# A change to a kernel

A Trainium2 kernel in raw Bass. Each change is traced through the code before it is run; then its result is given, and at the end why.

## The inputs

From the reference program:

~~~python
D_MODEL = 2048
BATCH = 1
SEQ = 256
DEPTH = 1
MIX_WIDTH = D_MODEL
MLA_WIDTH = D_MODEL // 2
HGRN_WIDTH = MIX_WIDTH - MLA_WIDTH
MLA_HEADS = 8
MLA_V_DIM = MLA_WIDTH // MLA_HEADS
MLA_NOPE_DIM = 128
MLA_ROPE_DIM = 64
MLA_Q_RANK = D_MODEL // 4
MLA_KV_RANK = D_MODEL // 8
ROPE_BASE = 10000.0
Q_BLOCK = 128
HGRN_HEADS = 8
HGRN_KEY_DIM = 128
HGRN_VAL_DIM = HGRN_WIDTH // HGRN_HEADS
HGRN_QK_WIDTH = HGRN_HEADS * HGRN_KEY_DIM
HGRN_CHUNK = 64
D_FF = 4 * D_MODEL
NORM_EPS = 1e-6
N_MOD = 6
IN_WIDTH = MLA_Q_RANK + MLA_KV_RANK + MLA_ROPE_DIM + 3 * HGRN_QK_WIDTH + 2 * HGRN_WIDTH
GRID_W = 64
WIN_R = 8
WIN_C = 16
ATTN_HEADS = 8
HEAD_DIM = 128
D_ATTN = ATTN_HEADS * HEAD_DIM
D_CONV = D_MODEL // 2
CONV_WIDTH = 31
CONV_PAD = CONV_WIDTH // 2
D_FF_2 = -(-8 * D_MODEL // (3 * 256)) * 256
EPS = 1e-6
IN_SPLITS = [D_ATTN, D_ATTN, D_ATTN, D_CONV, D_CONV, D_MODEL, D_MODEL]
N_IN = sum(IN_SPLITS)
_drawn_inputs = setup_inputs
def setup_inputs(seed=0):
    out = dict(first_inputs(seed))
    for name, value in second_inputs(seed + 1).items():
        if name != "x":
            out[name + "_2"] = value
    return out
def setup_inputs(seed=0):
    import zlib
    import numpy as np
    out = dict(_drawn_inputs(seed))
    spreads = {}
    factors = {'post_mix_g': 2.77,
     'pre_mlp_g': 2.831,
     'post_mlp_g': 2.819,
     'q_norm_g': 8.0,
     'kv_norm_g': 5.683,
     'hgrn_norm_g': 12.739,
     'hgrn_lb_logits_fwd': 3.093,
     'hgrn_lb_logits_bwd': 3.414,
     'rpb_2': 2.677,
     'conv_ln_b_2': 3.74,
     'b_dw_2': 2.782}
    for name, (base, spread) in spreads.items():
        noise = np.random.default_rng([zlib.crc32(name.encode()), seed]).standard_normal(out[name].shape)
        drawn = base * np.exp(spread * noise) if base else spread * noise
        out[name] = __import__('jax').numpy.asarray(drawn.astype(out[name].dtype))
    for name, factor in factors.items():
        out[name] = (out[name] * factor).astype(out[name].dtype)
    return out
~~~

## The kernel

This version passes the check below. Parts that the changes do not touch are left out, as marked.

~~~python
from contextlib import ExitStack
import numpy as np
import concourse.bass as bass
from concourse import mybir
F32 = mybir.dt.float32
F32R = mybir.dt.float32r
I32 = mybir.dt.int32
U8 = mybir.dt.uint8
ALU = mybir.AluOpType
ACT = mybir.ActivationFunctionType
AX = mybir.AxisListType
P = 128
T = 256
D = 2048
DT = D // P
HEADS = 8
KT = 4
CW = 256
NK = 2
NW = 512
SLOTS = 4
# ... lines 22 to 25 left out
EPS = 1e-6
Q_RANK, KV_RANK, ROPE = 512, 256, 64
D_FF, D_FF2 = 8192, 5632
N_MOD = 6
# ... lines 30 to 34 left out
PAD = TAPS // 2
LEVELS = [1, 2, 4, 8, 16, 32, 64]
N_STEPS = 2 * len(LEVELS)
ROUND_TAPS = 10, 4, 17
# ... lines 39 to 50 left out
C_IDENT, C_FLIP, C_RT, C_WIN, C_FREQ, C_HEAD = 0, 128, 256, 320, 384, 385
# ... lines 52 to 56 left out
    half = ROPE // 2
# ... lines 58 to 71 left out
        later, earlier = blocks[:, 1].ravel()[None], blocks[:, 0].ravel()[None]
# ... lines 73 to 81 left out
    def __init__(self, w, act, row_tile=0, row_tiles=DT, col0=0, width=CW, tiles=(0, P), out=None,
                 kind="plain", step=CW, tmp=None):
        self.w, self.act, self.row_tile, self.row_tiles = w, act, row_tile, row_tiles
        self.col0, self.width, self.tiles, self.out, self.kind = col0, width, tiles, out, kind
        self.step, self.tmp = step, tmp
        self.by_token = kind.startswith("tokens")
        depth = NK if self.by_token else KT
        self.chunks = [(k, min(depth, row_tiles - k)) for k in range(0, row_tiles, depth)]
class Phase:
    def __init__(self, name, iters, body, side=(), outer=False):
        self.name, self.iters, self.body, self.side = name, iters, body, list(side)
        self.chunks = [(b, k0, kn) for b, (lin, _, _) in enumerate(body) for k0, kn in lin.chunks]
        if outer:
            self.chunks.sort(key=lambda c: c[1])
        self.n_chunks = len(self.chunks)
        self.n_panels = len(body)
        self.slot_uses = [sum(j % SLOTS == s for j in range(self.n_chunks)) for s in range(SLOTS)]
# ... lines 99 to 101 left out
    pieces = 0
    for ph in phases:
        ph.piece0 = pieces
# ... lines 105 to 107 left out
    chunks, uses, panels, extras, halves = 0, list(uses), 0, 0, 0
    last = [None] * SLOTS
    for ph in phases:
        ph.chunk0, ph.use0, ph.panel0, ph.extra0, ph.half0 = chunks, list(uses), panels, extras, halves
        ph.last_before = list(last)
        for s in range(SLOTS):
            uses[s] += ph.slot_uses[s] * ph.iters
        ph.n_extra = sum(EXTRA[lin.kind] for lin, _, _ in ph.body)
# ... lines 116 to 123 left out
def build(nc, d, out):
    ctx = ExitStack()
    with ctx:
# ... lines 127 to 144 left out
        x_tok = place("x_tok", [P, 2, D], F32)
        acts_at = at[0]
        acts = place("acts", [P, DT, 2, T], F32R)
# ... lines 148 to 154 left out
        mods = place("mods", [P, N_MOD * DT], F32)
        gains = place("gains", [P, DT], F32)
        lb = place("lb", [P, 4, HEADS], F32)
        ring = place("ring", [P, 4, T], F32)
# ... lines 159 to 162 left out
        square = ring[:, 0:2, :].rearrange("p k t -> p (k t)")
        gate_col = place("gate_col", [P, DT], F32)
        lat_root = place("lat_root", [P, 2, 2], F32)
        y_sums = place("y_sums", [P, 2, D // NW], F32)
        x_sums = place("x_sums", [P, 2, D // NW], F32)
        y_root = place("y_root", [P, 2], F32)
        x_root = place("x_root", [P, 2], F32)
        big = at[0]
        size_tile = T * 4
        ps = ctx.enter_context(nc.psum_tensor("ps", [P, 8, 512], F32))
        ident = consts[:, C_IDENT:C_IDENT + P]
        v_rows = place("v_rows", [P, V_TILES, P], F32, big + 2 * D * 4)
        masks_i = place("masks_i", [P, 2 * len(LEVELS) * P // 2], I32, big + (2 * D + V_TILES * P) * 4)
        xh_0 = place("xh_0", [P, 2, D], F32, big + 24 * size_tile)
        x_turned = place("x_turned", [P, DT, T], F32, big + 48 * size_tile)
# ... lines 178 to 205 left out
        y_1 = place("y_1", [P, 2, D], F32, acts_at)
        xh_1 = place("xh_1", [P, 2, D], F32, big)
        row_1 = place("row_1", [P, D], F32, big + 16 * size_tile)
        ff_half = D_FF // 2 // P
        ff1 = place("ff1", [P, ff_half, 2, T], F32R, big)
        y_2 = place("y_2", [P, 2, D], F32, big + 2 * ff_half * size_tile)
        row_2 = place("row_2", [P, D], F32, big + (2 * ff_half + DT + 4) * size_tile)
# ... lines 213 to 229 left out
        y_4 = place("y_4", [P, 2, D], F32, acts_at)
# ... lines 231 to 247 left out
        w_or = lin(d["w_out"][0], acts[:, HEADS:], row_tile=HEADS, row_tiles=HEADS, width=NW, step=NW,
                   kind="tokens_add")
# ... lines 250 to 254 left out
        att_o = lin(d["w_attn_o_2"][0], heads_2, row_tiles=8, out=gate2[:, 0:16, :], kind="gated", tmp=tmp2)
        conv_o = lin(d["w_conv_o_2"][0], acts[:, 8:16], row_tiles=8, out=gate2[:, 0:16, :],
                     kind="gated_add", tmp=tmp2)
        out_2 = lin(d["w_out_2"][0], acts, width=NW, step=NW, kind="tokens")
# ... lines 259 to 262 left out
        phases = plan([
            Phase("in_s", 1, [(in_q, 0, 0), (in_kv, 0, 0), (l_v, 0, 0)], outer=True),
            Phase("in_v", 1, [(l_v, 1, 0)], sides(gate_a[0:6], range(1, 7))),
            Phase("uq", 1, [(uq, i, 0) for i in range(HEADS)], sides(gate_a[6:12], range(1, 7))),
            Phase("ukv", 1, [(ukv, i, 0) for i in range(HEADS)], sides(gate_a[12:15], (1, 3, 5))),
            Phase("in_f", 1, [(x, i, 0) for x in (l_f, l_b, l_q) for i in range(4)],
# ... lines 269 to 287 left out
        by_name = {ph.name: ph for ph in phases}
        landed = [sem(f"landed{s}") for s in range(SLOTS)]
        hi_ready = sem("hi_ready")
        lo_ready = sem("lo_ready")
        chunk_used = sem("chunk_used")
        half_ready = sem("half_ready")
        summed = sem("summed")
# ... lines 295 to 301 left out
        def chunk_seq(ph, it, j):
            return ph.chunk0 + it * ph.n_chunks + j
# ... lines 304 to 310 left out
        def panel_seq(ph, it, b):
            return ph.panel0 + it * ph.n_panels + b
# ... lines 313 to 327 left out
        def bank_pair(ph, b):
            return (ph.panel0 + b) % 2
        def summed_all(name):
            ph = by_name[name]
            return ph.panel0 + ph.n_panels * ph.iters
# ... lines 333 to 340 left out
            def __init__(self, sem_, base=0):
                self.sem, self.base = sem_, base
# ... lines 343 to 347 left out
        def count(name, steps):
            if name not in shared:
                shared[name] = [sem(name), 0]
            c = Count(*shared[name])
            shared[name][1] += steps
            return c
        class Split:
            def __init__(self, src, tiles, dst):
                self.src, self.tiles, self.dst = src, tiles, dst
                self.hi = count("split_hi", tiles // 2)
                self.lo = count("split_lo", tiles // 2)
        class Attention:
            def __init__(self, v, v_tok, prob, prob_t, dst, scale, bias=None, lag=1):
                self.dst = dst
                self.lag = lag
                self.v, self.v_tok, self.prob, self.prob_t = v, v_tok, prob, prob_t
                self.scale, self.bias = scale, bias
                self.v_turned = count("att_v_turned", UNITS)
                self.v_moved = count("att_v_moved", 4)
                self.scores = count("att_scores", UNITS)
                self.biased = count("att_biased", UNITS if bias is not None else 0)
                self.maxed = count("att_maxed", 2 * UNITS)
                self.exped = count("att_exped", UNITS)
                self.inverted = count("att_inverted", UNITS)
                self.normed = count("att_normed", UNITS)
                self.turned = count("att_turned", UNITS)
                self.moved = count("att_moved", UNITS)
                self.out = count("att_out", HEADS)
# ... lines 376 to 404 stand in the diff
        s_merged = Split(gate2, DT, acts)
# ... lines 406 to 411 stand in the diff
        const_set, cols_turned, cols_moved, x_parked = map(
            sem, ("const_set", "cols_turned", "cols_moved", "x_parked"))
        x_loads = sem("x_loads")
# ... lines 415 to 437 left out
        def _(sp):
# ... lines 439 to 487 left out
            for ph in phases[1:]:
                for j in range(ph.n_chunks):
# ... lines 490 to 492 left out
                    if ph.name == "w_or" and j == 6:
                        sp.wait_ge(ho_mm, HEADS)
                        load_x()
                if ph.iters > 1:
                    with sp.Fori(1, ph.iters) as it:
                        for j in range(ph.n_chunks):
                            chunk(ph, it, j, False)
# ... lines 500 to 506 stand in the diff
            sp.wait_ge(out_stored, 8 * 16)
        @block.gpsimd
        def _(pool):
            pool.dma_start(masks_i[:, :], d["masks"]).then_inc(late_loads, 16)
            for dst, src in vector_loads(d, v_rows, early=False):
                pool.dma_start(dst, src).then_inc(late_loads, 16)
            pool.dma_start(pos_i[ROPE:P, :],
                           d["positions"][0:1, :].to_broadcast([ROPE, T])).then_inc(pos_landed, 16)
            pool.wait_ge(summed, summed_all("down_1"))
            pool.wait_ge(*t_3.turned(DT))
            for r in range(GRID_ROWS):
                for i in range(GRID_ROWS):
                    src = bass.AP(d["rpb_2"].tensor,
# ... lines 520 to 524 left out
        def _(pe):
            def panel(ph, it, b, first):
# ... lines 527 to 531 left out
                for j in ids:
# ... lines 533 to 537 left out
                    for k in range(kn):
                        kk = k0 + k
                        at_first, at_last = j == ids[0] and k == 0, j == ids[-1] and k == kn - 1
                        for n, c in enumerate(lin_.tiles):
                            hi = w_hi[:, slot, k, c:c + P]
                            lo = w_lo[:, slot, k, c:c + P]
                            bank = 2 * pair + n
                            pe.matmul(ps[:, bank, :], hi, lin_.act[:, kk, :, :], start=at_first,
                                      stop=False, skip_group_check=True)
                            mm = pe.matmul(ps[:, bank, 0:T], lo, lin_.act[:, kk, 0, :], start=False,
# ... lines 548 to 568 stand in the diff
                if ph.name == "in_v":
                    pe.wait_ge(mods_done, BLOCKS)
                else:
# ... lines 572 to 590 stand in the diff
                    mm = pe.matmul(ps[:, 4 + k // 4, (k % 4) * P:(k % 4 + 1) * P],
                                   o.gain[:, k:k + 1].to_broadcast([P, P]), ident, start=True, stop=True)
                mm.then_inc(o.row_mm.sem, 1)
            def relu_tiles(name):
                return lambda k: (extra, by_name[name].extra0 + 3 * (k // 2))
            ready = {
                "uq": lambda k: (lat_lo, 6), "up_0": t_2.lo, "in_c": t_3.lo, "gate_up": t_4.lo,
                "w_oa": att1.lo, "w_or": lambda k: (h_lo, -(-k // 4)), "att_o": att2.lo,
                "conv_o": lambda k: s_conv.lo(k // 2), "out_2": lambda k: s_merged.lo(k // 2),
                "down_0": relu_tiles("up_0"), "down_1": relu_tiles("up_1"),
# ... lines 601 to 861 left out
            def before_up_0():
                pe.wait_ge(side_products, side_all("w_or"))
                pe.wait_ge(*o_1.row_moved(4))
                sum_mods(mod_acc, 2)
                pe.wait_ge(mods_done, 10)
                turn(t_2, range(8))
# ... lines 868 to 872 left out
            def before_in_c():
                turn(t_3, range(8))
# ... lines 875 to 890 left out
            def before_gate_up():
                turn(t_4, range(8))
# ... lines 893 to 913 left out
        def _(act):
            def round_chunk(ph, it, j, first):
                b, _, kn = ph.chunks[j]
                lin_, slot = ph.body[b][0], j % SLOTS
                uses = ph.use0[slot] + it * ph.slot_uses[slot] + j // SLOTS + 1
                act.wait_ge(landed[slot], uses * 16)
                free = freed(ph, it, j, first)
                if free is not None:
                    act.wait_ge(chunk_used, free)
                if lin_.by_token:
                    act.copy(wide[1][:, slot, 0:kn, 0:lin_.width],
                             wide[0][:, slot, 0:kn, 0:lin_.width]).then_inc(hi_ready, 1)
                else:
                    act.copy(w_hi[:, slot, 0:kn, 0:lin_.width],
                             w_raw[:, slot, 0:kn, 0:lin_.width]).then_inc(hi_ready, 1)
            def split(ph, it, b, first, ids):
                for j in ids:
                    round_chunk(ph, it, j, first)
                    if not (first and b == 0 and j < SLOTS):
                        beside(ph, it, j, first)
            def evict(ph, it, b, first):
                lin_ = ph.body[b][0]
                seq = panel_seq(ph, it, b)
                act.wait_ge(chunk_used, chunk_seq(ph, it, chunk_ids(ph, b)[-1]) + 1)
                if lin_.by_token:
                    token_squares(ph, b)
                    return
                pair, n = bank_pair(ph, b), len(lin_.tiles)
                if not (first and ph.panel0 + b < 2):
                    act.wait_ge(summed, seq - 1)
                act.copy(half_sum[:, pair, 0:n, :], ps[:, 2 * pair:2 * pair + n, T:2 * T]).then_inc(half_ready, 1)
                if lin_.kind == "gate":
                    act.wait_ge(summed, seq + 1)
                    if not first:
                        act.wait_ge(extra, extra_seq(ph, it, b))
                    act.activation(gate3[:, :, :], lin_.tmp[:, pair, :, :], ACT.Sigmoid).then_inc(sigmoid_ready, 1)
            def token_squares(ph, b):
# ... lines 951 to 953 left out
                if kind in ("tokens_raw", "tokens_part"):
                    cut = slice(p0 * lin_.step, p0 * lin_.step + lin_.width)
                    o = lin_.out[:, :, cut] if kind == "tokens_raw" else by_tokens[ph.name].y[:, :, cut]
                    if seq:
                        act.wait_ge(summed, seq)
                    act.copy(o, ps[:, bank:bank + 2, 0:lin_.width]).then_inc(summed, 1)
                    if ph.name == "in_s" and b < 2:
                        act.wait_ge(summed, seq + 1)
# ... lines 962 to 967 stand in the diff
                    if b or half:
                        act.wait_ge(*o.squared(2 * b + half))
                    if kind == "tokens":
                        if half == 1:
                            act.wait_ge(*o.weighed(b + 1))
                        src = ps[:, 2 * bank_pair(ph, b) + half, :]
                    else:
                        src = o.y[:, half, b * NW:(b + 1) * NW]
                    act.activation(square, src, ACT.Square,
                                   accum_out=y_sums[:, half, b:b + 1]).then_inc(o.squared.sem, 1)
# ... lines 978 to 984 left out
            def latent_norm():
# ... lines 986 to 988 left out
                for b, (tok, rank) in enumerate(((q_tok, Q_RANK), (kv_tok, KV_RANK))):
                    for half in range(2):
                        act.activation(tok[:, half, 0:rank], tok[:, half, 0:rank], ACT.Identity,
                                       scale=lat_root[:, b, half:half + 1]).then_inc(lat_scaled, 1)
            def latent_high():
                act.wait_ge(lat_turned, 1)
                for k in LATENT_ORDER:
                    src = ps[:, k % 4, k // 4 * T:(k // 4 + 1) * T]
                    if k == 6:
                        act.copy(kr[ROPE:P, :], src[ROPE:P]).then_inc(kr_moved, 1)
                    else:
                        act.activation(lat[:, k, 0, :], src, ACT.Identity, scale=latent_gain(k)).then_inc(lat_hi, 1)
            def keep_row(o):
                for i in range(4):
                    act.wait_ge(*o.row_mm(1))
                    act.copy(o.row[:, i * NW:(i + 1) * NW], ps[:, 4 + i, :]).then_inc(o.row_moved.sem, 1)
            def pieces():
# ... lines 1006 to 1035 stand in the diff
                    act.copy(s.dst[:, k:k + 2, 0, :], s.src[:, k:k + 2, :]).then_inc(s.hi.sem, 1)
            def move_values(tok, turned, moved):
                flat = tok.rearrange("p s h d -> p (s h d)")
                for i in range(4):
                    act.wait_ge(*turned(4 * i + 4))
                    act.copy(flat[:, i * 512:(i + 1) * 512], ps[:, 4 + i, :]).then_inc(moved.sem, 1)
            def attention_step(a, u):
                if u < UNITS:
                    act.wait_ge(*a.maxed(2 * u + 2))
                    if u >= 2:
                        act.wait_ge(*a.turned(u - 1))
                    src = ps[:, 4 + u % 2, 0:T] if a.bias is None else a.prob[:, u % 2, :]
                    act.activation(a.prob[:, u % 2, :], src, ACT.Exp, bias=small[:, u, 1:2],
                                   scale=a.scale if a.bias is None else 1.0,
                                   accum_out=small[:, u, 2:3]).then_inc(a.exped.sem, 1)
# ... lines 1051 to 1146 left out
            def hgrn_step(g):
# ... lines 1148 to 1159 left out
                if g == 24:
                    flat = qb[:].rearrange("p h t -> p (h t)")
                    squared = kf[:].rearrange("p h t -> p (h t)")
                    for i in range(4):
                        cut = slice(i * 512, (i + 1) * 512)
                        act.wait_ge(ho_mm, 2 * i + 2)
                        act.copy(flat[:, cut], ps[:, 4 + i, :]).then_inc(ho_moved, 1)
                        act.wait_ge(ho_moved, i + 1)
                        act.activation(squared[:, cut], flat[:, cut], ACT.Square).then_inc(ho_sq, 1)
                if g == 26:
                    root(rstd_h, ho_stat)
                if g == 29:
                    for i in range(2):
                        heads = slice(4 * i, 4 * i + 4)
                        act.wait_ge(h_out, 2 * i + 2)
# ... lines 1175 to 1193 stand in the diff
            def before_in_g():
                move_values(att2.v_tok[:], att2.v_turned, att2.v_moved)
            def before_conv_o():
                act.wait_ge(ln_norm, HEADS + 1)
                split_tiles(s_conv)
            def before_out_2():
                act.wait_ge(extra, extra_all("conv_o"))
# ... lines 1201 to 1216 stand in the diff
            def link(ins):
                ins.then_inc(dve_chain, 1)
                count[0] += 1
                dve.wait_ge(dve_chain, count[0])
            def remainder(ph, it, j):
                b, _, kn = ph.chunks[j]
                lin_, slot = ph.body[b][0], j % SLOTS
                dve.wait_ge(hi_ready, chunk_seq(ph, it, j) + 1)
                cut = (slice(None), slot, slice(0, kn), slice(0, lin_.width))
                raw, high, low = wide if lin_.by_token else (w_raw, w_hi, w_lo)
                dve.tensor_tensor(low[cut], raw[cut], high[cut].bitcast(F32), ALU.subtract).then_inc(lo_ready, 1)
            def split(ph, it, b, first, ids):
                for j in ids:
                    remainder(ph, it, j)
                    if not (first and b == 0 and j < SLOTS):
                        beside(ph, it, j, first)
# ... lines 1233 to 1294 left out
            def evict(ph, it, b, first):
# ... lines 1296 to 1326 left out
                else:
# ... lines 1328 to 1333 left out
                    hi = lin_.out[:, tiles, 0, :]
                    dve.tensor_scalar(hi, tmp, 1.0, None, ALU.mult).then_inc(extra, 1)
                    dve.wait_ge(extra, ex + 2)
                    dve.tensor_tensor(lin_.out[:, tiles, 1, :], tmp, hi.bitcast(F32), ALU.subtract).then_inc(extra, 1)
            def token_evict(ph, b):
                kind = ph.body[b][0].kind
# ... lines 1340 to 1345 stand in the diff
                    dve.tensor_tensor(o.y[:, :, cut], o.y[:, :, cut], ps[:, bank:bank + 2, :],
                                      ALU.add).then_inc(summed, 1)
                    if b:
                        weigh(o, b - 1)
                else:
                    if b == 0:
                        dve.wait_ge(*o.row_moved(4))
                    dve.tensor_tensor(o.y[:, 1, cut], ps[:, bank + 1, :], o.row[:, cut],
                                      ALU.mult).then_inc(o.weighed.sem, 1)
                    dve.wait_ge(*o.squared(2 * b + 1))
                    dve.tensor_tensor(o.y[:, 0, cut], ps[:, bank, :], o.row[:, cut],
                                      ALU.mult).then_inc(summed, 1)
            def weigh(o, b):
                cut = slice(b * NW, (b + 1) * NW)
                if b == 0:
                    dve.wait_ge(*o.row_moved(4))
                dve.wait_ge(*o.squared(2 * b + 2))
                dve.tensor_tensor(o.y[:, :, cut], o.y[:, :, cut],
                                  o.row[:, cut].rearrange("p (o n) -> p o n", o=1).to_broadcast([P, 2, NW]),
                                  ALU.mult).then_inc(o.weighed.sem, 1)
            def inverse_root(sums, ap, stat, squared):
                dve.wait_ge(*squared(8))
# ... lines 1368 to 1406 stand in the diff
                dve.wait_ge(*stat(3))
            def latent_norm():
                dve.wait_ge(lat_squared, 4)
                for b, rank in enumerate((Q_RANK, KV_RANK)):
                    dve.tensor_scalar(lat_root[:, b, :], lat_root[:, b, :], 1.0 / rank, EPS, ALU.mult,
                                      ALU.add).then_inc(lat_stat, 1)
                dve.wait_ge(lat_stat, 3)
                dve.reciprocal(lat_root[:, :, :], lat_root[:, :, :]).then_inc(lat_stat, 1)
# ... lines 1415 to 1421 left out
            def scale_gain(name, scale):
                link(dve.scalar_tensor_tensor(gains[:, :], mods[:, scale * DT:(scale + 1) * DT], 1.0,
                                              column(name, 0, DT), ALU.add, ALU.mult))
# ... lines 1425 to 1498 left out
            def take_mods(groups, before, bank=4):
                dve.wait_ge(mod_mm, before + groups)
                at_ = 8 * before
                dve.tensor_tensor(mods[:, at_:at_ + 8 * groups], ps[:, bank, 0:8 * groups],
                                  column("b_mod", at_, 8 * groups), ALU.add).then_inc(mods_done, groups)
                dve.wait_ge(mods_done, before + groups)
# ... lines 1505 to 1671 left out
            def rope(i):
# ... lines 1673 to 1678 left out
                turned = ps[r, 4 + i % 4, 0:n * T].rearrange("p (h t) -> p h t", t=T)
                sin, cos = (cos_sin[r, k:k + 1, :].to_broadcast([ROPE, n, T]) for k in (1, 0))
                dve.tensor_tensor(rot[r, 0:n, :], turned, sin, ALU.mult).then_inc(rot_done, 1)
                dve.tensor_tensor(x, x, cos, ALU.mult).then_inc(rot_done, 1)
# ... lines 1683 to 1704 stand in the diff
                dve.wait_ge(z_done, 1)
            def before_att_o():
                dve.wait_ge(summed, summed_all("in_g"))
                dve.wait_ge(conv_step, TAPS * HEADS)
                dve.wait_ge(gates_sig, 1)
            def before_conv_o():
                split_tiles(s_conv)
                dve.wait_ge(gates_sig, 2)
# ... lines 1713 to 1737 stand in the diff
            elif opening:
                opening()
            if first and b == 0 and ph.name in hooks:
                hooks[ph.name]()
            if first and b == 0:
                for j in ids[:SLOTS]:
                    beside(ph, it, j, first)
            split(ph, it, b, first, ids[SLOTS:])
    before = None
    for ph in phases:
        last = len(ph.body) - 1
        run(ph, 0, True, before)
        if ph.iters > 1:
# ... lines 1751 to 1757 stand in the diff
    for name, rows in VECTORS:
        src = d[name].rearrange("a (r p) -> (a r) p", p=P) if name != "w_dw_2" else \
            d[name][0].rearrange("j (r p) -> (j r) p", p=P)
        done = 0
        while done < rows:
            tile, at_row = divmod(COLUMN[name] + done, P)
# ... lines 1764 to 1781 left out
    for key, a in arrays.items():
# ... lines 1783 to 1787 left out
~~~

## The check

Each version is built for the chip and then run in the instruction-level simulator with its race detector on. The run must end, and the outputs must be finite and agree with the reference within bounds. A version can fail by a data race, a semaphore race, a deadlock, NaN or inf, wrong values, a read of memory that it has not written, or a refusal by the build. The simulator fills memory that was never written with NaN and refuses most reads of bytes that still belong to an earlier tile. The race detector takes semaphore waits and drains, with what follows from them, as order. Queue order serves between TensorE's matmuls and transposes, except in the row-tile case below; on another engine it does not order a compute instruction's write after an earlier compute instruction's read, whatever the distance. It also counts as data races, when nothing orders them, two engines on one PSUM bank and 32-partition quadrant, reads included; two matmuls from different row tiles of one tiling mode into one bank and quadrant; and two Pool instructions in which different Q7 cores both read or both write the same 16 partitions, the cores being counted from each operand's start partition. A wait on an engine's compute instruction covers its earlier compute instructions. Most reads of SBUF or PSUM bytes last written under another tensor's name are refused, padding included.

## Change 1, to the kernel above

~~~diff
--- before.py
+++ after.py
@@ -376,29 +376,31 @@
                 self.hi = count("att_hi", HEADS)
                 self.lo = count("att_lo", HEADS)
         class Tokens:
-            def __init__(self, y, row, gain):
-                self.y, self.row, self.gain = y, row, gain
+            def __init__(self, y, row, gain, partial=False):
+                self.y, self.row, self.gain, self.partial = y, row, gain, partial
                 self.row_mm = count("row_mm", 1)
                 self.row_moved = count("row_moved", 4)
+                self.first_half = count("first_half", 1)
+                self.half_added = count("y_half_added", 1 if partial else 0)
                 self.squared = count("y_squared", 8)
-                self.weighed = count("y_weighed", 4)
-                self.stat = count("y_stat", 3)
+                self.weighed = count("y_weighed", 5 if partial else 4)
+                self.stat = count("y_stat", 6)
                 self.added = count("x_added", 8)
         class Turn:
-            def __init__(self, xh, gain, shift=None, parked=None):
+            def __init__(self, xh, gain, shift=None, parked=None, halves=2):
                 self.xh, self.gain, self.shift, self.parked = xh, gain, shift, parked
                 self.squared = count("x_squared", 8)
-                self.stat = count("x_stat", 3)
+                self.stat = count("x_stat", 3 * halves)
                 self.scaled = count("xh_scaled", 8)
                 self.turned = count("xh_turned", DT)
                 self.ring = count("h_ring", DT if shift else 0)
                 self.hi = count("h_high", DT)
                 self.lo = count("h_low", DT)
-        t_1 = Turn(xh_0, gains, (mods, 0), x_turned)
+        t_1 = Turn(xh_0, gains, (mods, 0), x_turned, 1)
         att1 = Attention(kv1[:, :, 1, :], v1_tok, prob1, prob1_t, att_out, MLA_SCALE, lag=2)
-        o_1 = Tokens(y_1, row_1, gate_col)
+        o_1 = Tokens(y_1, row_1, gate_col, True)
         t_2 = Turn(xh_1, gains, (mods, 3 * DT))
-        o_2 = Tokens(y_2, row_2, gate_col)
+        o_2 = Tokens(y_2, row_2, gate_col, True)
         t_3 = Turn(y_2, column("mix_pre_g_2", 0, DT))
         att2 = Attention(v2, v2_tok, prob2, prob2_t, heads_2, NA_SCALE, bias, lag=2)
         s_conv = Split(zc, HEADS, acts[:, HEADS:2 * HEADS])
@@ -406,6 +408,8 @@
         o_3 = Tokens(y_3, row_3, column("mix_post_g_2", 0, DT))
         t_4 = Turn(y_3, column("ffn_pre_g_2", 0, DT))
         o_4 = Tokens(y_4, row_4, column("ffn_post_g_2", 0, DT))
+        last_of = {"w_or": o_1, "down_1": o_2, "out_2": o_3, "down_2": o_4}
+        scale_order = (0, 0), (1, 0), (0, 1), (1, 1), (0, 2), (1, 2), (0, 3), (1, 3)
         by_tokens = {"w_oa": o_1, "w_or": o_1, "down_0": o_2, "down_1": o_2, "out_2": o_3, "down_2": o_4}
         dve_chain = sem("dve_chain")
         loads = sem("loads")
@@ -500,7 +504,7 @@
                             for piece in pieces_at(ph, j):
                                 side(ph, it, *piece)
             for g in range(8):
-                quarter, half = divmod(g, 2)
+                half, quarter = divmod(g, 4)
                 cut = slice(quarter * NW, (quarter + 1) * NW)
                 sp.wait_ge(*o_4.added(g + 1))
                 sp.dma_start(out[0, half * P:(half + 1) * P, cut], y_4[:, half, cut]).then_inc(out_stored, 16)
@@ -548,21 +552,25 @@
                                            stop=at_last, skip_group_check=True)
                     mm.then_inc(chunk_used, 1)
                     beside(ph, j, first)
-            def token_chunk(ph, j):
+            def token_chunk(ph, j, halves=(0, 1)):
                 b, k0, kn = ph.chunks[j]
                 lin_, bank, slot = ph.body[b][0], token_bank(ph, b), j % SLOTS
                 ids = chunk_ids(ph, b)
-                pe.wait_ge(lo_ready, chunk_seq(ph, 0, j) + 1)
+                if halves[0] == 0:
+                    pe.wait_ge(lo_ready, chunk_seq(ph, 0, j) + 1)
                 for k in range(kn):
                     at_first, at_last = j == ids[0] and k == 0, j == ids[-1] and k == kn - 1
                     hi, lo = (wide[i][:, slot, k, 0:lin_.width] for i in (1, 2))
-                    for half in range(2):
+                    for half in halves:
                         o = ps[:, bank + half, 0:lin_.width]
                         a_hi, a_lo = (lin_.act[:, k0 + k, i, half * P:(half + 1) * P] for i in range(2))
                         pe.matmul(o, a_hi, hi, start=at_first, stop=False, skip_group_check=True)
                         pe.matmul(o, a_hi, lo, start=False, stop=False, skip_group_check=True)
                         mm = pe.matmul(o, a_lo, hi, start=False, stop=at_last, skip_group_check=True)
-                mm.then_inc(chunk_used, 1)
+                if halves[-1] == 1:
+                    mm.then_inc(chunk_used, 1)
+                elif j == ids[-1]:
+                    mm.then_inc(last_of[ph.name].first_half.sem, 1)
             def token_panel(ph, b):
                 lin_ = ph.body[b][0]
                 seq = panel_seq(ph, 0, b)
@@ -572,19 +580,24 @@
                     pe.wait_ge(summed, seq - 1)
                 if b >= 2 and lin_.kind == "tokens":
                     pe.wait_ge(*by_tokens[ph.name].squared(2 * (b - 1)))
-                for j in chunk_ids(ph, b):
+                ids = chunk_ids(ph, b)
+                by_half = ids[-SLOTS:] if ph.name in last_of and b == ph.n_panels - 1 else []
+                for j in ids[:len(ids) - len(by_half)]:
                     if b == 0 and ph.name in ready:
                         pe.wait_ge(*ready[ph.name](sum(ph.chunks[j][1:])))
                     token_chunk(ph, j)
                     beside(ph, j, True)
+                for half in range(2):
+                    for j in by_half:
+                        token_chunk(ph, j, (half,))
             def turn(t, tiles):
                 for k in tiles:
-                    if k >= 4:
-                        pe.wait_ge(*(t.ring if t.shift else t.lo)(k - 3))
-                    pe.wait_ge(*t.scaled(2 * (k // 4) + 2))
+                    if k >= 8 and k % 2 == 0:
+                        pe.wait_ge(*(t.ring if t.shift else t.lo)(k - 6))
+                    pe.wait_ge(*t.scaled((3, 4, 6, 8)[k // 4]))
                     for half in range(2):
-                        mm = pe.transpose(ps[:, 4 + k % 4, half * P:(half + 1) * P],
-                                          t.xh[:, half, k * P:(k + 1) * P], ident)
+                        c = k % 2 * T + half * P
+                        mm = pe.transpose(ps[:, 4 + k // 2 % 4, c:c + P], t.xh[:, half, k * P:(k + 1) * P], ident)
                     mm.then_inc(t.turned.sem, 1)
             def spread_row(o):
                 for k in range(DT):
@@ -962,6 +975,8 @@
                         latent_squares(b)
                     return
                 o = by_tokens[ph.name]
+                if ph.name in last_of and b == ph.n_panels - 1:
+                    return
                 if kind == "tokens_add":
                     act.wait_ge(summed, panel_seq(ph, 0, b) + 1)
                 for half in range(2):
@@ -1006,30 +1021,58 @@
                 for i in range(8):
                     quarter, half = divmod(i, 2)
                     yield i, half, slice(quarter * NW, (quarter + 1) * NW)
-            def turn_norm(t, o=None):
+            def turn_norm(t):
                 for i, half, cut in pieces():
-                    if o:
-                        act.wait_ge(*o.added(i + 1))
                     if i:
                         act.wait_ge(*t.squared(i))
                     act.activation(square, x_tok[:, half, cut], ACT.Square,
                                    accum_out=x_sums[:, half, i // 2:i // 2 + 1]).then_inc(t.squared.sem, 1)
                 root(x_root[:, :], t.stat)
                 act.wait_ge(*t.stat(3))
-                for i, half, cut in pieces() if o else sorted(pieces(), key=lambda p: p[1]):
+                for i, half, cut in sorted(pieces(), key=lambda p: p[1]):
                     act.activation(t.xh[:, half, cut], x_tok[:, half, cut], ACT.Identity,
                                    scale=x_root[:, half:half + 1]).then_inc(t.scaled.sem, 1)
-            def turn_high(t):
-                for k in range(DT):
+            def square_last(o, ph, half):
+                b = ph.n_panels - 1
+                act.wait_ge(*o.squared(2 * b + half))
+                if o.partial:
+                    if half:
+                        act.wait_ge(summed, panel_seq(ph, 0, b) + 1)
+                    else:
+                        act.wait_ge(*o.half_added(1))
+                    src = o.y[:, half, b * NW:(b + 1) * NW]
+                else:
+                    if half:
+                        act.wait_ge(chunk_used, chunk_seq(ph, 0, ph.n_chunks - 1) + 1)
+                    else:
+                        act.wait_ge(*o.first_half(1))
+                    src = ps[:, 2 * bank_pair(ph, b) + half, :]
+                act.activation(square, src, ACT.Square,
+                               accum_out=y_sums[:, half, b:b + 1]).then_inc(o.squared.sem, 1)
+            def square_stream(o, t, half):
+                for quarter in range(4):
+                    n = 4 * half + quarter
+                    act.wait_ge(*o.added(n + 1))
+                    if quarter:
+                        act.wait_ge(*t.squared(n))
+                    act.activation(square, x_tok[:, half, quarter * NW:(quarter + 1) * NW], ACT.Square,
+                                   accum_out=x_sums[:, half, quarter:quarter + 1]).then_inc(t.squared.sem, 1)
+            def scale_half(t, half, quarter):
+                act.wait_ge(*t.stat(3 * half + 3))
+                cut = slice(quarter * NW, (quarter + 1) * NW)
+                act.activation(t.xh[:, half, cut], x_tok[:, half, cut], ACT.Identity,
+                               scale=x_root[:, half:half + 1]).then_inc(t.scaled.sem, 1)
+            def turn_high(t, tiles):
+                for k in tiles:
                     if t.shift is not None:
                         act.wait_ge(*t.ring(k + 1))
                         act.copy(acts[:, k, 0, :], ring[:, k % 4, :]).then_inc(t.hi.sem, 1)
                     else:
-                        act.wait_ge(*t.turned(k + 1))
-                        act.activation(acts[:, k, 0, :], ps[:, 4 + k % 4, 0:T], ACT.Identity,
+                        act.wait_ge(*t.turned((k | 1) + 1))
+                        act.activation(acts[:, k, 0, :], ps[:, 4 + k // 2 % 4, k % 2 * T:(k % 2 + 1) * T], ACT.Identity,
                                        scale=t.gain[:, k:k + 1]).then_inc(t.hi.sem, 1)
-            def root(ap, stat):
-                act.wait_ge(*stat(1))
+            def root(ap, stat, half=0):
+                act.wait_ge(*stat(3 * half + 1))
                 act.activation(ap, ap, ACT.Sqrt).then_inc(stat.sem, 1)
             def split_tiles(s):
                 for k in range(0, s.tiles, 2):
@@ -1175,19 +1218,37 @@
                         act.copy(acts[:, HEADS + 4 * i:HEADS + 4 * i + 4, 0, :], qb[:, heads, :]).then_inc(h_hi, 1)
             def load_root():
                 act.activation(spare[:, 1:2], spare[:, 0:1], ACT.Sqrt)
-            def boundary(o, t):
-                root(y_root[:, :], o.stat)
-                turn_norm(t, o)
-                turn_high(t)
-            def before_up_0():
-                boundary(o_1, t_2)
+            def boundary(o, t, before, ph):
+                square_last(o, before, 0)
+                root(y_root[:, 0:1], o.stat, 0)
+                square_stream(o, t, 0)
+                act.wait_ge(*t.squared(4))
+                square_last(o, before, 1)
+                root(x_root[:, 0:1], t.stat, 0)
+                root(y_root[:, 1:2], o.stat, 1)
+                scale_half(t, 0, 0)
+                round_chunk(ph, 0, 0, True)
+                square_stream(o, t, 1)
+                root(x_root[:, 1:2], t.stat, 1)
+                scale_half(t, 1, 0)
+                scale_half(t, 0, 1)
+                scale_half(t, 1, 1)
+                for quarter in range(4):
+                    if quarter:
+                        round_chunk(ph, 0, quarter, True)
+                    turn_high(t, range(4 * quarter, 4 * quarter + 4))
+                    if quarter < 2:
+                        scale_half(t, 0, quarter + 2)
+                        scale_half(t, 1, quarter + 2)
+            def finish(o, ph):
+                for half in range(2):
+                    square_last(o, ph, half)
+                    root(y_root[:, half:half + 1], o.stat, half)
             def before_down_0():
                 keep_row(o_2)
             def gate_z():
                 act.wait_ge(summed, summed_all("in_c"))
                 act.activation(cb, cb, ACT.Sigmoid).then_inc(cb_sig, 1)
-            def before_in_c():
-                boundary(o_2, t_3)
             def before_att_o():
                 act.wait_ge(summed, summed_all("in_g"))
                 act.activation(gate2[:, 0:DT, :], gate2[:, 0:DT, :], ACT.Sigmoid).then_inc(gates_sig, 1)
@@ -1201,16 +1262,14 @@
                 split_tiles(s_merged)
                 keep_row(o_3)
                 load_root()
-            def before_gate_up():
-                boundary(o_3, t_4)
-            hooks = {"in_v": latent_norm,
-                     "up_0": before_up_0, "down_0": before_down_0, "in_c": before_in_c,
+            boundaries = {"up_0": (o_1, t_2), "in_c": (o_2, t_3), "gate_up": (o_3, t_4)}
+            hooks = {"in_v": latent_norm, "down_0": before_down_0,
                      "in_qk": gate_z, "in_g": before_in_g, "att_o": before_att_o,
-                     "conv_o": before_conv_o, "out_2": before_out_2, "gate_up": before_gate_up,
-                     "down_2": load_root}
+                     "conv_o": before_conv_o, "out_2": before_out_2, "down_2": load_root}
             start()
-            follow_stream(act, phases[1:], split, evict, hooks, beside, after_opening)
-            root(y_root[:, :], o_4.stat)
+            follow_stream(act, phases[1:], split, evict, hooks, beside, after_opening,
+                          lambda ph, before: boundary(*boundaries[ph.name], before, ph), boundaries)
+            finish(o_4, by_name["down_2"])
         @block.vector
         def _(dve):
             count = [0]
@@ -1340,6 +1399,8 @@
                 if kind in ("tokens_raw", "tokens_part"):
                     return
                 o = by_tokens[ph.name]
+                if ph.name in last_of and b == ph.n_panels - 1:
+                    return
                 cut, bank = slice(b * NW, (b + 1) * NW), 2 * bank_pair(ph, b)
                 dve.wait_ge(chunk_used, chunk_seq(ph, 0, chunk_ids(ph, b)[-1]) + 1)
                 if kind == "tokens_add":
@@ -1368,39 +1429,101 @@
                 link(dve.tensor_reduce(ap, sums[:, :, :], AX.X, ALU.add))
                 dve.tensor_scalar(ap, ap, 1.0 / D, EPS, ALU.mult, ALU.add).then_inc(stat.sem, 1)
                 invert_root(ap, stat)
-            def residual(o, to):
-                for i in range(8):
-                    quarter, half = divmod(i, 2)
+            def half_root(sums, ap, stat, half):
+                link(dve.tensor_reduce(ap[:, half:half + 1], sums[:, half, :], AX.X, ALU.add))
+                dve.tensor_scalar(ap[:, half:half + 1], ap[:, half:half + 1], 1.0 / D, EPS, ALU.mult,
+                                  ALU.add).then_inc(stat.sem, 1)
+            def half_inverse(ap, stat, half):
+                dve.wait_ge(*stat(3 * half + 2))
+                dve.reciprocal(ap[:, half:half + 1], ap[:, half:half + 1]).then_inc(stat.sem, 1)
+                dve.wait_ge(*stat(3 * half + 3))
+            def add_last(o, ph, half):
+                b = ph.n_panels - 1
+                if o.partial:
+                    if half:
+                        dve.wait_ge(chunk_used, chunk_seq(ph, 0, ph.n_chunks - 1) + 1)
+                    else:
+                        dve.wait_ge(*o.first_half(1))
+                    y = o.y[:, half, b * NW:(b + 1) * NW]
+                    ins = dve.tensor_tensor(y, y, ps[:, 2 * bank_pair(ph, b) + half, :], ALU.add)
+                    ins.then_inc(*((summed, 1) if half else (o.half_added.sem, 1)))
+            def weigh_last(o, ph, half):
+                b = ph.n_panels - 1
+                y, row = o.y[:, half, b * NW:(b + 1) * NW], o.row[:, b * NW:(b + 1) * NW]
+                if o.partial:
+                    dve.tensor_tensor(y, y, row, ALU.mult).then_inc(o.weighed.sem, 1)
+                else:
+                    ins = dve.tensor_tensor(y, ps[:, 2 * bank_pair(ph, b) + half, :], row, ALU.mult)
+                    ins.then_inc(*((summed, 1) if half else (o.weighed.sem, 1)))
+            def residual(o, ph, to, half):
+                if o.partial or not half:
+                    dve.wait_ge(*o.weighed(4 + half))
+                else:
+                    dve.wait_ge(summed, summed_all(ph.name))
+                for quarter in range(4):
                     cut = slice(quarter * NW, (quarter + 1) * NW)
                     dve.scalar_tensor_tensor(to[:, half, cut], o.y[:, half, cut], y_root[:, half:half + 1],
                                              x_tok[:, half, cut], ALU.mult, ALU.add).then_inc(o.added.sem, 1)
-            def turn_low(t):
+            def turn_low(t, ph):
                 for k in range(DT + 2):
+                    if k in (4, 8, 12):
+                        remainder(ph, 0, k // 4)
                     if t.shift is not None and k < DT:
                         tile, c0 = t.shift
                         if k >= 4:
                             dve.wait_ge(*t.lo(k - 3))
-                        if t.parked is None:
-                            dve.wait_ge(*t.turned(k + 1))
-                        src = ps[:, 4 + k % 4, 0:T] if t.parked is None else t.parked[:, k, :]
+                        dve.wait_ge(*t.turned((k | 1) + 1))
+                        src = ps[:, 4 + k // 2 % 4, k % 2 * T:(k % 2 + 1) * T]
                         dve.tensor_scalar(ring[:, k % 4, :], src, t.gain[:, k:k + 1],
                                           tile[:, c0 + k:c0 + k + 1], ALU.mult, ALU.add).then_inc(t.ring.sem, 1)
                     if k >= 2:
                         n = k - 2
-                        dve.wait_ge(*t.hi(n + 1))
+                        dve.wait_ge(*t.hi(n + 1 if t.shift else (n | 1) + 1))
                         hi = acts[:, n, 0, :].bitcast(F32)
                         if t.shift is not None:
                             ins = dve.tensor_tensor(acts[:, n, 1, :], ring[:, n % 4, :], hi, ALU.subtract)
                         else:
-                            ins = dve.scalar_tensor_tensor(acts[:, n, 1, :], ps[:, 4 + n % 4, 0:T],
+                            src = ps[:, 4 + n // 2 % 4, n % 2 * T:(n % 2 + 1) * T]
+                            ins = dve.scalar_tensor_tensor(acts[:, n, 1, :], src,
                                                            t.gain[:, n:n + 1], hi, ALU.mult, ALU.subtract)
                         ins.then_inc(t.lo.sem, 1)
                 dve.wait_ge(*t.lo(DT))
-            def boundary(o, t, phase):
-                inverse_root(y_sums, y_root[:, :], o.stat, o.squared)
-                dve.wait_ge(summed, summed_all(phase))
-                residual(o, x_tok)
-                inverse_root(x_sums, x_root[:, :], t.stat, t.squared)
+            def boundary(o, t, before, ph):
+                if o.partial:
+                    weigh(o, 2)
+                add_last(o, before, 0)
+                dve.wait_ge(*o.squared(7))
+                half_root(y_sums, y_root, o.stat, 0)
+                weigh_last(o, before, 0)
+                half_inverse(y_root, o.stat, 0)
+                if ph.name == "up_0":
+                    dve.wait_ge(x_loads, 64)
+                residual(o, before, x_tok, 0)
+                add_last(o, before, 1)
+                dve.wait_ge(*t.squared(4))
+                half_root(x_sums, x_root, t.stat, 0)
+                dve.wait_ge(*o.squared(8))
+                half_root(y_sums, y_root, o.stat, 1)
+                half_inverse(x_root, t.stat, 0)
+                weigh_last(o, before, 1)
+                half_inverse(y_root, o.stat, 1)
+                residual(o, before, x_tok, 1)
+                remainder(ph, 0, 0)
+                if ph.name == "up_0":
+                    take_mods(2, 8)
+                    scale_gain("pre_mlp_g", 4)
+                dve.wait_ge(*t.squared(8))
+                half_root(x_sums, x_root, t.stat, 1)
+                half_inverse(x_root, t.stat, 1)
+                turn_low(t, ph)
+            def finish(o, ph):
+                for half in range(2):
+                    add_last(o, ph, half)
+                    dve.wait_ge(*o.squared(7 + half))
+                    half_root(y_sums, y_root, o.stat, half)
+                    weigh_last(o, ph, half)
+                    half_inverse(y_root, o.stat, half)
+                    residual(o, ph, o.y, half)
             def invert_root(ap, stat):
                 dve.wait_ge(*stat(2))
                 dve.reciprocal(ap, ap).then_inc(stat.sem, 1)
@@ -1683,22 +1806,9 @@
                 dve.wait_ge(rot_done, 3 * i + 2)
                 dve.tensor_tensor(x, x, rot[r, 0:n, :], ALU.add).then_inc(rot_done, 1)
                 dve.wait_ge(rot_done, 3 * i + 3)
-            def before_up_0():
-                weigh(o_1, 3)
-                dve.wait_ge(*o_1.weighed(4))
-                take_mods(2, 8)
-                scale_gain("pre_mlp_g", 4)
-                dve.wait_ge(x_loads, 64)
-                boundary(o_1, t_2, "w_or")
-                turn_low(t_2)
             def before_down_0():
                 take_mods(2, 10)
                 gate_gain("post_mlp_g", 5)
-            def before_in_c():
-                weigh(o_2, 3)
-                dve.wait_ge(*o_2.weighed(4))
-                boundary(o_2, t_3, "down_1")
-                turn_low(t_3)
             def gate_z():
                 dve.wait_ge(cb_sig, 1)
                 dve.tensor_tensor(z, ca, cb, ALU.mult).then_inc(z_done, 1)
@@ -1713,25 +1823,27 @@
             def before_out_2():
                 dve.wait_ge(extra, extra_all("conv_o"))
                 split_tiles(s_merged)
-            def before_gate_up():
-                boundary(o_3, t_4, "out_2")
-                turn_low(t_4)
+            boundaries = {"up_0": (o_1, t_2), "in_c": (o_2, t_3), "gate_up": (o_3, t_4)}
             hooks = {"in_v": latent_norm,
-                     "up_0": before_up_0,
-                     "down_0": before_down_0, "in_c": before_in_c, "in_qk": gate_z,
-                     "att_o": before_att_o, "conv_o": before_conv_o, "out_2": before_out_2,
-                     "gate_up": before_gate_up}
+                     "down_0": before_down_0, "in_qk": gate_z,
+                     "att_o": before_att_o, "conv_o": before_conv_o, "out_2": before_out_2}
             start()
-            follow_stream(dve, phases[1:], split, evict, hooks, beside)
-            inverse_root(y_sums, y_root[:, :], o_4.stat, o_4.squared)
-            dve.wait_ge(summed, summed_all("down_2"))
-            residual(o_4, y_4)
-def follow_stream(eng, phases, split, evict, hooks, beside, opening=None):
+            follow_stream(dve, phases[1:], split, evict, hooks, beside,
+                          boundary=lambda ph, before: boundary(*boundaries[ph.name], before, ph),
+                          boundaries=boundaries)
+            finish(o_4, by_name["down_2"])
+def follow_stream(eng, phases, split, evict, hooks, beside, opening=None, boundary=None, boundaries=()):
     def run(ph, it, first, before):
         for b in range(len(ph.body)):
             ids = chunk_ids(ph, b)
-            split(ph, it, b, first, ids[:SLOTS])
-            if b:
+            turned = first and b == 0 and ph.name in boundaries
+            if turned:
+                boundary(ph, before[0])
+            else:
+                split(ph, it, b, first, ids[:SLOTS])
+            if turned:
+                pass
+            elif b:
                 evict(ph, it, b - 1, first)
             elif before:
                 evict(*before)
@@ -1751,7 +1863,6 @@
             with eng.Fori(1, ph.iters) as it:
                 run(ph, it, False, (ph, it - 1, last, False))
         before = (ph, ph.iters - 1, last, ph.iters == 1)
-    evict(*before)
 def chunk_ids(ph, b):
     return [j for j, (bb, _, _) in enumerate(ph.chunks) if bb == b]
 def vector_loads(d, v_rows, early):
~~~

### Trace

1. Hunks in order.
- Tokens/Turn: `partial`, `first_half`, `half_added`; `weighed` 5 or 4, `stat` 6; t_1 keeps `stat` 3 through `halves=1`.
- `last_of`, `scale_order`: names only; the second has no printed use.
- SP: output stores go half by half, waiting on `added`.
- PE: the last four chunks of a final token panel run half 0, then half 1; `turn` packs two tiles per bank in banks 4 to 7.
- ACT: `token_squares` skips final panels; new `square_last`, `square_stream`, `scale_half`, `boundary`, `finish`.
- DVE: final-panel evict skipped; `half_root`, `half_inverse`, `add_last`, `weigh_last`, per-half `residual`, `turn_low` with `remainder`, `boundary`, `finish`.
- `follow_stream`: a boundary replaces the split and the previous evict; the closing evict is removed.

2. PE halves. w_or has 8 row tiles at NK=2, so 4 chunks in its last panel; all four are in `by_half`. Half 0 runs chunks 12 to 15 with `start=at_first` at 12 and `stop=at_last` at 15, then increments `first_half`. Half 1 repeats this in `bank + 1` and increments `chunk_used` four times, in order. Does holding all four slots block loading? `ids[-SLOTS:]` occupies each of four slots once and needs only earlier chunks released. Does half 1 lack `lo_ready`? Half 0 waited for each chunk on the same queue. The halves use separate banks, so `first_mm` in one clears no bits of the other, as the Trainium skill's PSUM page states for the zero region. Down_1 and out_2 leave their earlier chunks ordinary. `beside` is skipped for these four; whether pieces fall there is in left-out lines, so nothing is concluded.

3. Final panel, partial case. `weigh(o, 2)` waits `squared(6)`, available from ACT's evict of panel 2. `add_last` half 0 waits `first_half`, reads bank+0 while PE writes bank+1, and increments `half_added`. ACT waits that, squares y, and reaches `squared` 7. DVE waits 7 before reducing and before multiplying y in place. Half 1: `chunk_used`, `summed`, ACT square, `squared` 8, then `weigh_last`. `weighed` runs 3, 4, 5, matching `weighed(4 + half)`. Is y's first write ordered before the add? PE's panel waited `summed, seq - 1`, which covers w_oa's copies, and DVE waited on PE. Ordered.

4. Final panel, full-token case. ACT squares bank+0 after `first_half`; DVE reads that bank only after `squared(7)`. Half 1 is the same with `chunk_used` and 8. The simultaneous ACT and DVE read that the Trainium skill's PSUM page calls a collision is therefore excluded. `weighed` reaches 4 at half 0; half 1 increments `summed`. Half 0 of panels 0 to 2 incremented `summed`, but those DVE writes precede the instruction giving weighed 4, and the wait covers earlier instructions.

5. Root semaphores. For o: half 0 gives 1 (DVE), 2 (ACT), 3 (DVE); half 1 gives 4, 5, 6. `half_root(y, 1)` comes after half 0's inverse, so 4 cannot arrive early. For t, half 0 finishes at 3 before half 1's root. Circular wait? ACT: square_last 0, root y0, stream 0, square_last 1, root x0, root y1. DVE: residual 0, add_last 1, wait t.squared 4, root x0 part, wait o.squared 8, root y1 part, inverse x0. Each wait has its increment earlier in the other list. ACT `scale_half(t, 0, 0)` then has stat 3; `round_chunk` 0 precedes DVE's `remainder` 0. Residual 1 feeds `square_stream` 1, whose squared 8 releases DVE. No cycle.

6. The `square` scratch in ring. Stream quarter 0 has no own `squared` wait after `square_last`. The intervening root waits for stat 1, which DVE issues after `squared(7)`; for half 1, root y1 waits stat 4 after `squared(8)`. Quarters 1 to 3 wait on `t.squared(n)`. DVE writes ring only after `t.squared(8)`. The write-after-write question closes there.

7. Scaling order is (0,0), (1,0), (0,1), (1,1), then quarters 2 and 3 in pairs. Tiles 0-3 need count 2 and wait 3; 4-7 wait 4; 8-11 wait 6; 12-15 wait 8. All suffice. For t_3 and t_4, xh is y itself: half 0's overwrite follows stat 3, half 1's follows stat 6, both after the corresponding residual reads.

8. Turning banks. Tiles 0,1 share bank 4; tile 8 returns to it after ring or lo count 2. Tile 14 needs count 8. With shift, DVE waits `turned((k | 1) + 1)`, so both transposes are complete. Without shift, ACT waits the pair and DVE's low part waits `hi` for the pair, so the readers do not share a bank; ACT goes on to the next one. Tile 15 waits hi 16.

9. Interleaving. DVE at k=4 waits for ACT's chunk 1, which follows turn_high 0-3. In the shift case rings 1-4 exist already; otherwise `turned(4)` is enough. At k=8, chunk 2 follows highs 4-7, needing ring 8 or turned 8, both prior. At k=12, chunk 3 follows highs 8-11, needing ring 12, or turned 12, whose lo count 4 is passed at k=5. The printed turns cover 0-7; the later ones are left out, and the count DVE needs for lo(8), turned 10, is the same as before.

10. Removed hooks. The x_loads wait now precedes residual 0. `take_mods(2, 8)` moved later, but PE waits `mods_done` 10 before turning, and nothing ahead of it on DVE needs those turns. `scale_gain` ends in a `link` wait before turn_low. Xh_1 and acts are written after half 1's completion, when w_or's operands are finished.

11. Tail and t_1. `finish` meets squared 7, then four `added` increments, then squared 8 and four more; SP's half-major g matches them. In `follow_stream`, skipped evicts are exactly the final panels handled by boundary or finish. Turn_low lost its parked branch and gained a parameter; t_1's opening code is left out, so no fault is shown.

12. Forecast: the riskiest access is the low part reading a bank shared by two tiles beside ACT; `t.hi((n | 1) + 1)` closes it. The printed lines show no fault; the remaining risk is in the left-out opening and side pieces.

Verdict before the run: it passes the check (chance of passing: 72 in 100).

### Result

The version passed the check. It also gave the right result on a Trainium2 chip.

## Why change 1 passed

A near version failed with a data race:

~~~text
PsumBankConflict: PSUM bank conflict (core 0): DVE READ(ps) and the earlier PE WRITE(ps) both use PSUM bank 4, partitions 0-31, and nothing orders them: the earlier instruction is PE instruction #2786 and engine DVE is only synchronized with PE instructions through #2778.
Prior Instruction I-5267 :  PE Matmult out=[dt.float32@ps_set+2432:[[4096, 128], [1, 128]]] in=[dt.float32@consts_56_set:[[401, 128], [1, 128]], dt.float32@xh_1_105_set+2560:[[4096, 128], [1, 128]]] start_tensor_calc=True stop_tensor_calc=True is_transpose=True tile_size=(128, 128) tile_position=(0, 0)  update:S[xh_turned]++1
[cut]
~~~

From that version to this one:

~~~diff
--- before.py
+++ after.py
@@ -593,10 +593,10 @@
             def turn(t, tiles):
                 for k in tiles:
-                    if k >= 8:
-                        pe.wait_ge(*(t.ring if t.shift else t.lo)(k - 7))
+                    if k >= 8 and k % 2 == 0:
+                        pe.wait_ge(*(t.ring if t.shift else t.lo)(k - 6))
                     pe.wait_ge(*t.scaled((3, 4, 6, 8)[k // 4]))
                     for half in range(2):
-                        c = k // 4 % 2 * T + half * P
-                        mm = pe.transpose(ps[:, 4 + k % 4, c:c + P], t.xh[:, half, k * P:(k + 1) * P], ident)
+                        c = k % 2 * T + half * P
+                        mm = pe.transpose(ps[:, 4 + k // 2 % 4, c:c + P], t.xh[:, half, k * P:(k + 1) * P], ident)
                     mm.then_inc(t.turned.sem, 1)
             def spread_row(o):
@@ -1069,6 +1069,6 @@
                         act.copy(acts[:, k, 0, :], ring[:, k % 4, :]).then_inc(t.hi.sem, 1)
                     else:
-                        act.wait_ge(*t.turned(k + 1))
-                        act.activation(acts[:, k, 0, :], ps[:, 4 + k % 4, k // 4 % 2 * T:(k // 4 % 2 + 1) * T], ACT.Identity,
+                        act.wait_ge(*t.turned((k | 1) + 1))
+                        act.activation(acts[:, k, 0, :], ps[:, 4 + k // 2 % 4, k % 2 * T:(k % 2 + 1) * T], ACT.Identity,
                                        scale=t.gain[:, k:k + 1]).then_inc(t.hi.sem, 1)
             def root(ap, stat, half=0):
@@ -1473,16 +1473,16 @@
                         if k >= 4:
                             dve.wait_ge(*t.lo(k - 3))
-                        dve.wait_ge(*t.turned(k + 1))
-                        src = ps[:, 4 + k % 4, k // 4 % 2 * T:(k // 4 % 2 + 1) * T]
+                        dve.wait_ge(*t.turned((k | 1) + 1))
+                        src = ps[:, 4 + k // 2 % 4, k % 2 * T:(k % 2 + 1) * T]
                         dve.tensor_scalar(ring[:, k % 4, :], src, t.gain[:, k:k + 1],
                                           tile[:, c0 + k:c0 + k + 1], ALU.mult, ALU.add).then_inc(t.ring.sem, 1)
                     if k >= 2:
                         n = k - 2
-                        dve.wait_ge(*t.hi(n + 1))
+                        dve.wait_ge(*t.hi(n + 1 if t.shift else (n | 1) + 1))
                         hi = acts[:, n, 0, :].bitcast(F32)
                         if t.shift is not None:
                             ins = dve.tensor_tensor(acts[:, n, 1, :], ring[:, n % 4, :], hi, ALU.subtract)
                         else:
-                            src = ps[:, 4 + n % 4, n // 4 % 2 * T:(n // 4 % 2 + 1) * T]
+                            src = ps[:, 4 + n // 2 % 4, n % 2 * T:(n % 2 + 1) * T]
                             ins = dve.scalar_tensor_tensor(acts[:, n, 1, :], src,
                                                            t.gain[:, n:n + 1], hi, ALU.mult, ALU.subtract)
~~~

The version could most easily have broken in `turn`, where two tiles share each of PSUM banks 4 to 7.

In the near version tile k used bank `4 + k % 4`, so tiles 0 and 4 shared bank 4. A DVE read released by `t.turned(k + 1)` could meet the transpose of a tile four later. The message shows this: a DVE read of bank 4, with a PE transpose into `ps_set+2432` (column 384 of bank 4, if the offset counts elements) reading `xh_1` at +2560, which is half 1 of tile 4. DVE was synchronized with PE only through an earlier instruction. That DVE was reading tile 0 is likely; the message does not print its operand.

Now the sharing tiles are neighbours: `ps[:, 4 + k // 2 % 4, c:c + P]`. DVE waits `t.turned((k | 1) + 1)`, so both tiles are written before either is read. Reuse from tile 8 waits for `k - 6` of `ring` or `lo`, hence for both earlier readers. Without shift, `hi` of `(n | 1) + 1` keeps the DVE subtraction off a bank ACT is still reading.

The deciding rule, one bank and quadrant across two engines needing an order even at disjoint columns, is in the check and on the PSUM skill page. The near version on a chip: not run.

The trace in hindsight. Step 8 decided it, naming both shared-bank waits. Step 9 is false in one phrase, "the count DVE needs for lo(8), turned 10"; its "whose lo count 4 is passed at k=5" is true. Tile 10 waits for count 10 - 6 = 4, and lo 4 is issued at k=5, so the lo count holds; but without shift, lo(8) is n=7, needing `hi` 8 and so `turned` 8, while with shift it is issued at k=9, after ring 10 and `turned` 10. Only the no-shift case makes the phrase wrong; "is the same as before" is true in both cases, for the old counts were also `turned(8)` without shift and `turned(10)` with it. Steps 2, 9 and 11 touched left-out lines (side pieces, later turns, the opening); the `token_panel` wait that step 3 used is printed. The pass settles these for the simulator; the chip run gave the right result.

To carry over. When a change packs two PE outputs into one PSUM bank and quadrant read by another engine, check that the reader waits for both writes, unless the second write waits for the first output's read, and that the bank's next write waits for both reads, whatever columns each uses.
